# A change to a kernel

A Trainium2 kernel in raw Bass. Each change is traced through the code before it is run; then its result is given, and at the end why.

## The inputs

From the reference program:

~~~python
D_MODEL = 1024
BATCH = 1
SEQ = 1024
DEPTH = 1
ATT_HEADS = 8
ATT_KV_HEADS = 2
ATT_GROUP = ATT_HEADS // ATT_KV_HEADS
ATT_HEAD_DIM = 64
WINDOW = 128
ATT_BLOCK = 128
ROPE_THETA = 500000.0
ROPE_DIM = ATT_HEAD_DIM // 4
DN_HEADS = 4
DN_KEY_DIM = 128
DN_VAL_DIM = 128
DN_CONV = 4
DN_CHUNK = 64
ATT_Q_W = ATT_HEADS * ATT_HEAD_DIM
ATT_KV_W = ATT_KV_HEADS * ATT_HEAD_DIM
DN_QK_W = DN_HEADS * DN_KEY_DIM
DN_V_W = DN_HEADS * DN_VAL_DIM
DN_QKV_W = 2 * DN_QK_W + DN_V_W
MIX_W = ATT_Q_W + DN_V_W
IN_W = ATT_Q_W + 2 * ATT_KV_W + DN_QKV_W + DN_V_W + 2 * DN_HEADS
IN_SPLITS = (ATT_Q_W,
             ATT_Q_W + ATT_KV_W,
             ATT_Q_W + 2 * ATT_KV_W,
             ATT_Q_W + 2 * ATT_KV_W + DN_QKV_W,
             ATT_Q_W + 2 * ATT_KV_W + DN_QKV_W + DN_V_W,
             ATT_Q_W + 2 * ATT_KV_W + DN_QKV_W + DN_V_W + DN_HEADS)
PEER_HEADS = 8
PEER_KEYS = 128
PEER_EXPERTS = PEER_KEYS * PEER_KEYS
PEER_QDIM = 256
PEER_HALF = PEER_QDIM // 2
def setup_inputs(seed: int = 0):
    key = jax.random.key(seed)
    ks = jax.random.split(key, 17)
    f32 = jnp.float32
    def nrm(k, shape, scale):
        return jax.random.normal(k, shape, f32) * scale
    def gain(k, shape):
        return 1.0 + 0.02 * jax.random.normal(k, shape, f32)
    return {
        'x': nrm(ks[0], (BATCH, SEQ, D_MODEL), 1.0),
        'norm1_w': gain(ks[1], (DEPTH, D_MODEL)),
        'w_in': nrm(ks[2], (DEPTH, D_MODEL, IN_W), D_MODEL ** -0.5),
        'att_q_norm': gain(ks[3], (DEPTH, ATT_HEAD_DIM)),
        'att_k_norm': gain(ks[4], (DEPTH, ATT_HEAD_DIM)),
        'att_sinks': nrm(ks[5], (DEPTH, ATT_HEADS), 0.5),
        'dn_conv_w': nrm(ks[6], (DEPTH, DN_CONV, DN_QKV_W), DN_CONV ** -0.5),
        'dn_A_log': jnp.log(jax.random.uniform(ks[7], (DEPTH, DN_HEADS), f32, 1.0, 16.0)),
        'dn_dt_bias': 1.0 + 0.1 * jax.random.normal(ks[8], (DEPTH, DN_HEADS), f32),
        'dn_out_norm': gain(ks[9], (DEPTH, DN_VAL_DIM)),
        'w_out': nrm(ks[10], (DEPTH, MIX_W, D_MODEL), MIX_W ** -0.5),
        'norm2_w': gain(ks[11], (DEPTH, D_MODEL)),
        'peer_w_query': nrm(ks[12], (DEPTH, D_MODEL, PEER_HEADS * PEER_QDIM), D_MODEL ** -0.5),
        'peer_sub_keys1': nrm(ks[13], (DEPTH, PEER_KEYS, PEER_HALF), PEER_HALF ** -0.5),
        'peer_sub_keys2': nrm(ks[14], (DEPTH, PEER_KEYS, PEER_HALF), PEER_HALF ** -0.5),
        'peer_expert_down': nrm(ks[15], (DEPTH, PEER_EXPERTS, D_MODEL), D_MODEL ** -0.5),
        'peer_expert_up': nrm(ks[16], (DEPTH, PEER_EXPERTS, D_MODEL), PEER_HEADS ** -0.5),
    }
def setup_inputs(seed=0):
    import zlib
    import numpy as np
    out = dict(_drawn_inputs(seed))
    spreads = {}
    factors = {'att_q_norm': 6.416,
     'att_k_norm': 6.986,
     'att_sinks': 200.0,
     'dn_dt_bias': 37.891,
     'dn_out_norm': 9.298,
     'dn_A_log': 4.795,
     'norm2_w': 9.699}
    for name, (base, spread) in spreads.items():
        noise = np.random.default_rng([zlib.crc32(name.encode()), seed]).standard_normal(out[name].shape)
        drawn = base * np.exp(spread * noise) if base else spread * noise
        out[name] = jnp.asarray(drawn.astype(out[name].dtype))
    for name, factor in factors.items():
        out[name] = (out[name] * factor).astype(out[name].dtype)
    return out
~~~

## The kernel

This version passes the check below. Parts that the changes do not touch are left out, as marked.

~~~python
from contextlib import ExitStack
import numpy as np
import concourse.bass as bass
from concourse import mybir
F32 = mybir.dt.float32
U32 = mybir.dt.uint32
ALU = mybir.AluOpType
ACT = mybir.ActivationFunctionType
AX = mybir.AxisListType
P = 128
SEQ, D = 1024, 1024
TILES, KT = SEQ // P, D // P
AH, KVH, HD, ROPE = 8, 2, 64, 16
DH, DK, CONV = 4, 128, 4
QK_W = (AH + KVH) * HD
# ... lines 16 to 18 left out
IN_W = BETA0 + 2 * DH
CH = 512
N_IN, N_OUT, N_QRY = -(-IN_W // CH), D // CH, 4
CHUNKS = N_IN + N_OUT + N_QRY
PH, NKEY, TOPK = 8, 128, 16
SLOTS = PH * TOPK
EPS = 1e-6
LEVELS = 7
RING = 8
DOT_LEAD = 8
DIAG_LEAD = 4
HALF = SLOTS // 2
NW = 2
DIAGS = 16
NEG = -1e30
R_QK, R_DT, R_AL, R_SINK, R_DNW, R_N2 = 0, QK_W, QK_W + DH, QK_W + 2 * DH, QK_W + 2 * DH + AH, QK_W + 2 * DH + AH + DK
R_W = R_N2 + D
C_ID, C_ONE, C_TRI, C_LEV = 0, P, 2 * P, 3 * P
C_M0 = C_LEV + LEVELS * P
C_M1 = C_M0 + 2 * P
C_IOTA = C_M1 + 2 * P
C_EPS = C_IOTA + TOPK
# ... lines 41 to 47 stand in the diff
        self.sem, self.n = sem, n
    def upto(self, t, k):
        return t * self.n + k
def chunk_cols(c):
    return min(CH, IN_W - c * CH) if c < N_IN else CH
def build(nc, x_rope, weights, experts_down, experts_up, rows, cols, consts, out):
    with ExitStack() as ctx:
        def sb(name, shape, dt=F32):
            return ctx.enter_context(nc.sbuf_tensor(name, shape, dt))
        def sem(name):
            return ctx.enter_context(nc.semaphore(name))
        def steps(name, n):
            return Steps(sem(name), n)
# ... lines 61 to 67 left out
        hT = sb("hT", [P, KT, P])
        proj = sb("proj", [P, IN_W])
# ... lines 70 to 72 left out
        bufA = sb("bufA", [P, 2048])
        bufB = sb("bufB", [P, 2048])
        st = sb("st", [P, 96])
# ... lines 76 to 80 left out
        mix = sb("mix", [P, D])
        x2 = sb("x2", [P, D])
        h2 = sb("h2", [P, D])
        x2c = sb("x2c", [P, D])
# ... lines 85 to 91 stand in the diff
        gsum = sb("gsum", [P, 2, PH])
        idx = sb("idx", [P, SLOTS], U32)
        idxc = sb("idxc", [P, SLOTS], U32)
        idxu = sb("idxu", [P, SLOTS], U32)
        gatesc = sb("gatesc", [P, SLOTS])
        dots = sb("dots", [P, SLOTS])
        act_s = sb("act_s", [P, SLOTS])
        wgt = sb("wgt", [P, SLOTS])
        diag = sb("diag", [P, DIAGS, P])
        W = ctx.enter_context(nc.psum_tensor("W", [P, 6, 512], F32))
# ... lines 102 to 104 left out
        iota16 = cst[:, C_IOTA:C_IOTA + TOPK]
        eps = cst[:, C_EPS:C_EPS + 1]
        norm1 = col[:, K_N1:K_N1 + KT]
        convw = col[:, K_CONV:K_CONV + CONV * 12].rearrange("p (i b) -> p i b", i=CONV)
        keysT = col[:, K_KEYS:K_KEYS + 2 * NKEY].rearrange("p (s k) -> p s k", s=2)
# ... lines 110 to 120 left out
        qk = yflat[:, 0:QK_W]
        qk2 = yflat[:, QK_W:2 * QK_W].rearrange("p (n d) -> p n d", d=HD)
        rope_c = yflat[:, 2 * QK_W:2 * QK_W + 160].rearrange("p (n s e) -> p n s e", s=2, e=8)
        rope_s = ya[:, 0:2, 0:80].rearrange("p s (n e) -> p n s e", e=8)
        qs_s, ktok, o_sq = yb[:, 0:4, :], yb[:, 4:8, :], yb[:, 8:12, :]
        kd = ktok
        o_dn = ya[:, 0:4, :]
# ... lines 128 to 134 stand in the diff
        out_sb = mix
        def bank(b, n=4):
            return W[:, b, :].rearrange("p (n i) -> p n i", n=n)
        def flat(ap):
            return ap.rearrange("p a b -> p (a b)")
        def over_last(ap, n):
            return ap.unsqueeze(2).broadcast_to([P, ap.shape[1], n])
        def over_mid(ap, n):
            return ap.unsqueeze(1).broadcast_to([P, n, ap.shape[1]])
        consts_in = sem("consts_in")
        x_in = sem("x_in")
        w_in = [sem(f"w_in{i}") for i in range(NW)]
# ... lines 147 to 150 left out
        N1 = steps("norm1_step", 6)
        MM = steps("chunk_mm", CHUNKS)
        MV = steps("window_moved", 1)
        EV = steps("chunk_out", N_IN + N_QRY)
        AT = steps("att_step", 19)
        PT = steps("probs_t", 5)
        DN = steps("dn_step", 16)
        GT = steps("gate_step", 21)
        SG = steps("silu_gate", 1)
        CO = steps("core_step", 18)
        LV = steps("level_step", 4 * LEVELS)
        LM = steps("level_mask", LEVELS)
# ... lines 163 to 169 stand in the diff
        down_free = sem("down_free")
        gelu_done = sem("gelu_done")
        wgt_done = sem("wgt_done")
        diag_done = sem("diag_done")
        up_free = sem("up_free")
        out_ready = sem("out_ready")
        stored = sem("stored")
# ... lines 177 to 179 left out
        def interleaved(eng, segments, slots, lead=0, hand=lambda t: None, final=lambda u, t: None):
            assert len(segments) == len(SEG_SLOTS)
            for seg in segments:
                seg(0)
            hand(0)
            slots(0, 0, lead)
            final(None, 0)
            with eng.Fori(1, TILES) as t:
                k = lead
                for seg, n in zip(segments, SEG_SLOTS):
                    seg(t)
                    slots(t - 1, min(k, SLOTS), min(k + n, SLOTS))
                    k += n
                hand(t)
                slots(t, 0, lead)
                final(t - 1, t)
            slots(TILES - 1, lead, SLOTS)
            final(TILES - 1, None)
        @block.sync
        def _(sp):
# ... lines 200 to 218 stand in the diff
            for reg in (tile_no, late_no, down_no, up_no):
                pool.reg_mov(reg, DIAGS - RING if reg is up_no else 0)
            def wait_next(sem_, reg):
                pool.reg_add(reg, reg, 1)
                pool.wait_ge(consts_in, 48)
                pool.wait_ge(sem_, reg)
# ... lines 225 to 248 left out
        def _(pe):
            pe.wait_ge(consts_in, 48)
            pe.sem_inc(up_free, DIAGS)
            def chunk(t, c, dst, src):
                pe.wait_ge(w_in[c % NW], t * PER_W + 16 * (c // NW + 1))
                n = chunk_cols(c)
                wc = wring[:, c % NW, 0:KT * n].rearrange("p (k n) -> p k n", k=KT)
                for k in range(KT):
                    last = pe.matmul(dst[:, 0:n], src[:, k, :], wc[:, k, :], start=k == 0, stop=k == KT - 1)
                last.then_inc(MM.sem, 1)
            def transposes(dst, blocks):
                for j, b in enumerate(blocks):
                    last = pe.transpose(dst[:, j, :], b, ident)
# ... lines 262 to 280 stand in the diff
                    last = transposes(bank(2 + g), [proj[:, DN0 + P * b:DN0 + P * b + P]
                                                    for b in range(4 * g, 4 * g + 4)])
                last.then_inc(DN.sem, 1)
                pe.wait_ge(AT.sem, AT.upto(t, 8))
                transposes(bank(0), [flat(qk2[:, 2 * j:2 * j + 2, :]) for j in range(4)])
                pe.transpose(W[:, 1, 0:P], flat(qk2[:, AH:AH + KVH, :]), ident).then_inc(AT.sem, 1)
            def scores_seg(t):
                pe.wait_ge(AT.sem, AT.upto(t, 11))
# ... lines 289 to 294 left out
                last.then_inc(AT.sem, 1)
            def pv_seg(t):
                pe.wait_ge(AT.sem, AT.upto(t, 17))
# ... lines 298 to 309 left out
            def qk_norm_seg(t):
# ... lines 311 to 317 left out
            def decay_seg(t):
                pe.wait_ge(PT.sem, PT.upto(t, 5))
                pe.wait_ge(GT.sem, GT.upto(t, 14))
                pe.matmul(W[:, 0, 0:DH], tri, gs[:, 13, :], start=True, stop=True).then_inc(GT.sem, 1)
# ... lines 322 to 324 left out
            def core_a(t):
# ... lines 326 to 340 left out
            def level(m):
                def seg(t):
                    pe.wait_ge(LM.sem, LM.upto(t, m + 1))
                    if m:
                        pe.wait_ge(LV.sem, LV.upto(t, 4 * m))
                    else:
                        pe.wait_ge(CO.sem, CO.upto(t, 4))
                    for hh in range(DH):
                        last = pe.matmul(bank(2)[:, hh, :], lm[:, m % 2, hh, :], inv[:, hh, :], start=True, stop=True)
                    last.then_inc(LV.sem, 1)
                    pe.wait_ge(LV.sem, LV.upto(t, 4 * m + 2))
                    for hh in range(DH):
                        last = pe.matmul(bank(4)[:, hh, :], yy[:, hh, :], invT[:, hh, :], start=True, stop=True)
                    if m < LEVELS - 1:
                        for hh in range(DH):
                            last = pe.matmul(bank(3)[:, hh, :], invT[:, hh, :], yy[:, hh, :], start=True, stop=True)
                    last.then_inc(LV.sem, 1)
                return seg
            def core_b(t):
                pe.wait_ge(LV.sem, LV.upto(t, 4 * LEVELS))
# ... lines 361 to 367 left out
                    last = pe.matmul(bank(4)[:, hh, :], kd[:, hh, :], vn[:, hh, :], start=True, stop=True)
                last.then_inc(CO.sem, 1)
            def mix_seg(t):
# ... lines 371 to 405 stand in the diff
                if k0 == 0:
                    pe.wait_ge(handed_late, u + 1)
                for k in range(k0, k1):
                    pe.wait_ge(diag_done, u * SLOTS + k + 1)
                    pe.wait_ge(up_in[k % RING], u * PER_RING + 16 * (k // RING + 1))
                    for c in range(2):
                        last = pe.matmul(acc[:, c, :], diag[:, k % DIAGS, :],
                                         up_ring[:, k % RING, CH * c:CH * c + CH],
# ... lines 414 to 417 left out
        def _(act):
            act.wait_ge(consts_in, 48)
            act.activation(gs[:, 23, :], row[:, R_AL:R_AL + DH], ACT.Exp).then_inc(negA.sem, 1)
            def norm1_seg(t):
                if not isinstance(t, int):
                    act.wait_ge(idx_ready, t)
                act.wait_ge(x_in, t * 16 + 16)
                act.activation(h, xt[:, 0:D], ACT.Square, accum_out=st[:, 0:1]).then_inc(N1.sem, 1)
                act.wait_ge(N1.sem, N1.upto(t, 1))
                act.activation(st[:, 1:2], st[:, 0:1], ACT.Sqrt, bias=eps, scale=1.0 / D).then_inc(N1.sem, 1)
                act.wait_ge(N1.sem, N1.upto(t, 3))
                act.activation(h, xt[:, 0:D], ACT.Copy, scale=st[:, 2:3]).then_inc(N1.sem, 1)
# ... lines 430 to 446 stand in the diff
                    last = act.copy(cin[:, 4 * g:4 * g + 4, CONV - 1:], bank(2 + g))
                last.then_inc(DN.sem, 1)
                act.wait_ge(AT.sem, AT.upto(t, 9))
                act.copy(qT[:, :, :], bank(0)).then_inc(AT.sem, 1)
            def scores_seg(t):
                act.wait_ge(AT.sem, AT.upto(t, 16))
                for hh in range(AH):
                    act.activation(bufA[:, 256 * hh:256 * hh + 256], bufA[:, 256 * hh:256 * hh + 256], ACT.Exp,
                                   bias=st[:, 40 + hh:41 + hh], accum_out=st[:, 56 + hh:57 + hh])
                act.activation(st[:, 64:72], st[:, 48:56], ACT.Exp).then_inc(AT.sem, 1)
            def pv_seg(t):
# ... lines 458 to 461 left out
            def qk_norm_seg(t):
# ... lines 463 to 465 left out
                act.activation(yb[:, 0:8, :], ya[:, 0:8, :], ACT.Square).then_inc(DN.sem, 1)
                act.wait_ge(DN.sem, DN.upto(t, 12))
                act.activation(yb[:, 0:8, :], W[:, 2:4, :].rearrange("p b (n i) -> p (b n) i", n=4), ACT.Sqrt,
                               bias=eps).then_inc(DN.sem, 1)
# ... lines 470 to 472 left out
                act.copy(vtok, bank(5)).then_inc(SG.sem, 1)
            def decay_seg(t):
                act.wait_ge(GT.sem, GT.upto(t, 3))
                act.activation(gs[:, 3, :], gs[:, 2, :], ACT.Exp)
                act.activation(gs[:, 4, :], proj[:, BETA0:BETA0 + DH], ACT.Exp, scale=-1.0).then_inc(GT.sem, 1)
# ... lines 478 to 481 left out
                act.activation(gs[:, 17:20, :], gs[:, 14:17, :], ACT.Exp).then_inc(GT.sem, 1)
            def none(t):
                pass
            def level(m):
                def seg(t):
                    act.wait_ge(LV.sem, LV.upto(t, 4 * m + 1))
                    act.copy(yy[:, :, :], bank(2)).then_inc(LV.sem, 1)
                return seg
            def core_b(t):
                act.wait_ge(CO.sem, CO.upto(t, 7))
                act.copy(vn[:, :, :], bank(2)).then_inc(CO.sem, 1)
                act.wait_ge(CO.sem, CO.upto(t, 11))
                act.activation(o_sq, o_dn, ACT.Square).then_inc(CO.sem, 1)
                act.wait_ge(CO.sem, CO.upto(t, 13))
                act.activation(gs[:, 21, :], gs[:, 20, :], ACT.Sqrt, bias=eps, scale=1.0 / DK).then_inc(CO.sem, 1)
            def mix_seg(t):
                act.wait_ge(OU.sem, OU.upto(t, 1))
                for g in range(2):
                    last = act.copy(hT[:, 4 * g:4 * g + 4, :], bank(g))
                last.then_inc(OU.sem, 1)
            def norm2_seg(t):
                act.wait_ge(OU.sem, OU.upto(t, 3))
                act.activation(h, x2[:, :], ACT.Square, accum_out=st[:, 80:81]).then_inc(OU.sem, 1)
                act.wait_ge(OU.sem, OU.upto(t, 4))
                act.activation(st[:, 81:82], st[:, 80:81], ACT.Sqrt, bias=eps, scale=1.0 / D).then_inc(OU.sem, 1)
                act.wait_ge(OU.sem, OU.upto(t, 8))
# ... lines 508 to 526 stand in the diff
                    act.activation(act_s[:, k:k + 2], dots[:, k:k + 2], ACT.Gelu).then_inc(gelu_done, 1)
                    act.wait_ge(gelu_done, u * (SLOTS // 2) + k // 2 + 1)
                    for j in (k, k + 1):
                        act.activation(wgt[:, j:j + 1], act_s[:, j:j + 1], ACT.Copy,
                                       scale=gatesc[:, j:j + 1]).then_inc(wgt_done, 1)
                    act.wait_ge(wgt_done, u * SLOTS + k + 2)
                    for j in (k, k + 1):
# ... lines 534 to 547 stand in the diff
            def wait_before_max(stage, t, k):
                if isinstance(t, int):
                    dve.wait_ge(stage.sem, stage.upto(t, k))
                    return
                dve.reg_mul(level_reg, t, stage.n)
                dve.reg_add(level_reg, level_reg, k)
                dve.wait_ge(consts_in, 48)
                dve.wait_ge(stage.sem, level_reg)
# ... lines 556 to 559 left out
            dve.wait_ge(consts_in, 48)
            dve.wait_ge(negA.sem, 1)
            dve.tensor_scalar(gs[:, 22, :], gs[:, 23, :], -1.0, None, ALU.mult).then_inc(negA.sem, 1)
            dve.wait_ge(negA.sem, 2)
            dve.wait_ge(cleared, 4)
            def norm1_seg(t):
                dve.wait_ge(N1.sem, N1.upto(t, 2))
                dve.reciprocal(st[:, 2:3], st[:, 1:2]).then_inc(N1.sem, 1)
                dve.wait_ge(N1.sem, N1.upto(t, 5))
# ... lines 569 to 571 left out
                last.then_inc(N1.sem, 1)
            def none(t):
                pass
            def qk_seg(t):
                dve.wait_ge(AT.sem, AT.upto(t, 1))
                dve.tensor_reduce(st[:, 10:20], h[:, 0:QK_W].rearrange("p (n d) -> p n d", d=HD), AX.X,
                                  ALU.add).then_inc(AT.sem, 1)
                dve.wait_ge(AT.sem, AT.upto(t, 3))
                dve.reciprocal(st[:, 30:40], st[:, 20:30]).then_inc(AT.sem, 1)
                dve.wait_ge(AT.sem, AT.upto(t, 4))
                qk3 = qk.rearrange("p (n d) -> p n d", d=HD)
                dve.tensor_tensor(qk3, proj[:, 0:QK_W].rearrange("p (n d) -> p n d", d=HD),
                                  over_last(st[:, 30:40], HD), ALU.mult).then_inc(AT.sem, 1)
                dve.wait_ge(AT.sem, AT.upto(t, 5))
# ... lines 586 to 612 left out
            def softmax_seg(t):
# ... lines 614 to 632 left out
            def conv_seg(t):
# ... lines 634 to 652 left out
            def qk_norm_seg(t):
# ... lines 654 to 659 left out
            def decay_seg(t):
# ... lines 661 to 706 left out
            def core_a(t):
# ... lines 708 to 714 left out
                dve.tensor_tensor(lt, lt, bank(1), ALU.mult).then_inc(CO.sem, 1)
# ... lines 716 to 722 left out
                dve.tensor_tensor(rr, vb, ks_s, ALU.subtract).then_inc(CO.sem, 1)
                dve.tensor_tensor(kd, ktok, over_last(gs[:, 17, :], P), ALU.mult)
            def level(m):
                def seg(t):
                    if m < LEVELS - 1:
                        masked(t, m + 1).then_inc(LM.sem, 1)
                    dve.wait_ge(LV.sem, LV.upto(t, 4 * m + 3))
                    if m < LEVELS - 1:
                        dve.tensor_tensor(inv, inv, bank(3), ALU.subtract)
                    dve.tensor_tensor(invT, invT, bank(4), ALU.subtract).then_inc(LV.sem, 1)
                return seg
            def core_b(t):
                dve.wait_ge(CO.sem, CO.upto(t, 9))
                dve.tensor_tensor(o_dn, qs_s, bank(3), ALU.add)
                dve.tensor_tensor(state[:, :, :], state[:, :, :], over_last(gs[:, 18, :], P),
                                  ALU.mult).then_inc(CO.sem, 1)
                dve.wait_ge(CO.sem, CO.upto(t, 10))
                dve.tensor_tensor(state[:, :, :], state[:, :, :], bank(4), ALU.add).then_inc(CO.sem, 1)
                dve.wait_ge(CO.sem, CO.upto(t, 12))
                dve.tensor_reduce(gs[:, 20, :], o_sq, AX.X, ALU.add).then_inc(CO.sem, 1)
                dve.wait_ge(CO.sem, CO.upto(t, 14))
                dve.reciprocal(gs[:, 20, :], gs[:, 21, :]).then_inc(CO.sem, 1)
                dve.wait_ge(CO.sem, CO.upto(t, 15))
                dve.tensor_tensor(o_dn, o_dn, over_last(gs[:, 20, :], P), ALU.mult).then_inc(CO.sem, 1)
                dve.wait_ge(CO.sem, CO.upto(t, 16))
                dve.tensor_tensor(o_dn, o_dn, over_mid(dn_w, DH), ALU.mult).then_inc(CO.sem, 1)
                dve.wait_ge(CO.sem, CO.upto(t, 17))
                dve.tensor_tensor(mix[:, 512:D], flat(o_dn), proj[:, GATE0:BETA0], ALU.mult).then_inc(CO.sem, 1)
            def out_seg(t):
                dve.wait_ge(MM.sem, MM.upto(t, N_IN + N_OUT))
                dve.tensor_tensor(x2[:, :], xt[:, 0:D], flat(W[:, 2:4, :]), ALU.add).then_inc(OU.sem, 1)
            def norm2_seg(t):
                dve.wait_ge(OU.sem, OU.upto(t, 5))
                dve.reciprocal(st[:, 82:83], st[:, 81:82]).then_inc(OU.sem, 1)
                dve.wait_ge(OU.sem, OU.upto(t, 6))
# ... lines 758 to 846 stand in the diff
                    down = down_ring[:, k % RING, :]
                    dve.tensor_tensor_reduce(out=down, in0=down, in1=h2c[:, :], scale=1.0, scalar=0.0,
                                             op0=ALU.mult, op1=ALU.add, accum_out=dots[:, k:k + 1]).then_inc(down_free, 1)
            def hand(t):
                if not isinstance(t, int):
                    dve.wait_ge(down_free, t * SLOTS + RING)
                    dve.wait_ge(wgt_done, t * SLOTS)
                dve.wait_ge(idx_ready, t + 1)
                dve.tensor_copy(idxc[:, :], idx[:, :])
                dve.tensor_copy(idxu[:, 0:HALF], idx[:, 0:HALF])
                dve.tensor_copy(gatesc[:, :], flat(gates[:, :, :]))
                dve.tensor_copy(h2c[:, :], h2[:, :]).then_inc(handed, 1)
                dve.wait_ge(handed, t + 1)
            def final(u, t):
                if u is not None:
                    dve.wait_ge(up_free, u * SLOTS + DIAGS + SLOTS)
                    dve.tensor_tensor(out_sb[:, :], x2c[:, :], flat(acc[:, :, :]), ALU.add).then_inc(out_ready, 1)
                    dve.wait_ge(out_ready, u + 1)
                if t is not None:
                    dve.tensor_copy(idxu[:, HALF:SLOTS], idx[:, HALF:SLOTS])
                    dve.tensor_copy(x2c[:, :], x2[:, :]).then_inc(handed_late, 1)
            dve.sem_inc(down_free, RING)
            interleaved(dve, segments, slots, DOT_LEAD, hand, final)
def kernel(x, norm1_w, w_in, att_q_norm, att_k_norm, att_sinks, dn_conv_w, dn_A_log, dn_dt_bias, dn_out_norm,
# ... lines 871 to 884 left out
    def chunks(w):
        out_ = np.zeros((-(-w.shape[1] // CH), P, KT * CH), np.float32)
        for c in range(out_.shape[0]):
            part = w[:, c * CH:(c + 1) * CH]
# ... lines 889 to 911 left out
~~~

## The check

Each version is built for the chip and then run in the instruction-level simulator with its race detector on. The run must end, and the outputs must be finite and agree with the reference within bounds. A version can fail by a data race, a semaphore race, a deadlock, NaN or inf, wrong values, a read of memory that it has not written, or a refusal by the build. The simulator fills memory that was never written with NaN and refuses most reads of bytes that still belong to an earlier tile. The race detector takes semaphore waits and drains, with what follows from them, as order. Queue order serves between TensorE's matmuls and transposes, except in the row-tile case below; on another engine it does not order a compute instruction's write after an earlier compute instruction's read, whatever the distance. It also counts as data races, when nothing orders them, two engines on one PSUM bank and 32-partition quadrant, reads included; two matmuls from different row tiles of one tiling mode into one bank and quadrant; and two Pool instructions in which different Q7 cores both read or both write the same 16 partitions, the cores being counted from each operand's start partition. A wait on an engine's compute instruction covers its earlier compute instructions. Most reads of SBUF or PSUM bytes last written under another tensor's name are refused, padding included.

## Change 1, to the kernel above

~~~diff
--- before.py
+++ after.py
@@ -41,7 +41,8 @@
 C_W = C_EPS + 1
 K_N1, K_CONV, K_KEYS = 0, KT, KT + CONV * 12
 K_W = K_KEYS + 2 * NKEY
-SEG_SLOTS = [4, 6, 6, 4, 6, 4, 4, 4, 4] + [4] * LEVELS + [4, 4, 6, 2, 8, 6, 4, 4, 4, 4, 12]
+SEG_SLOTS = ([4, 2] + [4] * N_IN + [4, 6, 4, 4, 6, 4] + [2] * LEVELS + [4, 4, 2, 4, 4]
+             + [4] * N_QRY + [4, 8, 8, 2])
 assert sum(SEG_SLOTS) == SLOTS and all(n % 2 == 0 for n in SEG_SLOTS)
 class Steps:
     def __init__(self, sem, n):
@@ -85,7 +86,7 @@
         h2c = sb("h2c", [P, D])
         v16 = sb("v16", [P, 2 * PH, TOPK])
         i16 = sb("i16", [P, 2 * PH, TOPK], U32)
-        top = sb("top", [P, PH, TOPK])
+        top_s = sb("top_s", [P, PH, TOPK])
         sel = sb("sel", [P, PH, TOPK], U32)
         sab = sb("sab", [P, 2, SLOTS], U32)
         gates = sb("gates", [P, PH, TOPK])
@@ -128,7 +129,6 @@
         dec = proj[:, 0:512].rearrange("p (h i) -> p h i", h=DH)
         lm = proj[:, DN0:DN0 + 1024].rearrange("p (n h i) -> p n h i", n=2, h=DH)
         intra = proj[:, DN0 + 1024:DN0 + 1536].rearrange("p (h i) -> p h i", h=DH)
-        sc2 = proj[:, 0:2048].rearrange("p (n k) -> p n k", k=NKEY)
         sabf = mix[:, 0:256].rearrange("p (s m) -> p s m", s=2)
         pick = mix[:, 256:512].rearrange("p (s m) -> p s m", s=2)
         i16f = mix[:, 512:768].rearrange("p (n k) -> p n k", k=TOPK)
@@ -163,7 +163,8 @@
         OU = steps("out_step", 9)
         QT = steps("query_t", 2 * N_QRY)
         SC = steps("key_scores", N_QRY)
-        TK = steps("topk_step", 20)
+        TK = steps("topk_step", 15 * N_QRY)
+        SM = steps("gate_softmax", 4)
         idx_ready = sem("idx_ready")
         handed = sem("handed")
         handed_late = sem("handed_late")
@@ -200,19 +201,45 @@
             sp.dma_start(cst[:, :], consts).then_inc(consts_in, 16)
             sp.dma_start(row[:, :], rows.broadcast_to([P, R_W])).then_inc(consts_in, 16)
             sp.dma_start(col[:, :], cols).then_inc(consts_in, 16)
-            def loads(t):
+            counted = sp.alloc_register("counted")
+            def wait_apart(sem_, t, n, k):
+                if isinstance(t, int):
+                    sp.wait_ge(sem_, t * n + k)
+                    return
+                sp.reg_mul(counted, t, n)
+                sp.reg_add(counted, counted, k)
+                sp.wait_ge(consts_in, 48)
+                sp.wait_ge(sem_, counted)
+            def load_x(t):
                 tok = slice(0, P) if isinstance(t, int) else bass.ds(t * P, P)
-                if not isinstance(t, int):
-                    sp.wait_ge(OU.sem, OU.upto(t - 1, 3))
                 sp.dma_start(xt[:, :], x_rope[tok, :]).then_inc(x_in, 16)
-                for c in range(CHUNKS):
-                    if not (isinstance(t, int) and c < NW):
+            def load_chunks(t, chunks, first=False):
+                for c in chunks:
+                    if not first:
                         sp.wait_ge(MM.sem, MM.upto(t, c - NW + 1))
                     n = chunk_cols(c)
                     sp.dma_start(wring[:, c % NW, 0:KT * n], weights[c, :, 0:KT * n]).then_inc(w_in[c % NW], 16)
-            loads(0)
-            with sp.Fori(1, TILES) as t:
-                loads(t)
+            def next_tile(t):
+                wait_apart(OU.sem, t, OU.n, 3)
+                load_x(t + 1)
+                load_chunks(t + 1, range(NW))
+            def store_before(t):
+                u = t - 1
+                tok = slice(u * P, u * P + P) if isinstance(u, int) else bass.ds(u * P, P)
+                wait_apart(out_ready, t, 1, 0)
+                sp.dma_start(out[tok, :], out_sb[:, :]).then_inc(stored, 16)
+                sp.wait_ge(stored, u * 16 + 16)
+            load_x(0)
+            load_chunks(0, range(NW), first=True)
+            load_chunks(0, range(NW, CHUNKS))
+            next_tile(0)
+            with sp.Fori(1, TILES - 1) as t:
+                load_chunks(t, range(NW, CHUNKS))
+                next_tile(t)
+                store_before(t)
+            load_chunks(TILES - 1, range(NW, CHUNKS))
+            store_before(TILES - 1)
+            store_before(TILES)
         @block.gpsimd
         def _(pool):
             tile_no, late_no, down_no, up_no = (pool.alloc_register(n) for n in ("tile_no", "late_no", "down_no", "up_no"))
@@ -262,19 +289,18 @@
                 return last
             def norm1_seg(t):
                 if not isinstance(t, int):
-                    pe.wait_ge(TK.sem, TK.upto(t - 1, 4))
+                    pe.wait_ge(idx_ready, t)
                 pe.wait_ge(N1.sem, N1.upto(t, 4))
                 transposes(bank(0), [h[:, P * j:P * j + P] for j in range(4)])
                 transposes(bank(1), [h[:, P * j:P * j + P] for j in range(4, 8)]).then_inc(N1.sem, 1)
-            def proj_a(t):
-                pe.wait_ge(N1.sem, N1.upto(t, 6))
-                for c in range(3):
-                    chunk(t, c, W[:, 2 + c, :], hT)
-            def proj_b(t):
-                for c in range(3, N_IN):
+            def project(c):
+                def seg(t):
+                    if c == 0:
+                        pe.wait_ge(N1.sem, N1.upto(t, 6))
                     if c >= 4:
                         pe.wait_ge(EV.sem, EV.upto(t, c - 3))
                     chunk(t, c, W[:, 2 + c % 4, :], hT)
+                return seg
             def transpose_seg(t):
                 pe.wait_ge(EV.sem, EV.upto(t, N_IN))
                 for g in range(3):
@@ -371,35 +397,40 @@
                 pe.wait_ge(CO.sem, CO.upto(t, 18))
                 transposes(bank(0), [mix[:, P * j:P * j + P] for j in range(4)])
                 transposes(bank(1), [mix[:, P * j:P * j + P] for j in range(4, 8)]).then_inc(OU.sem, 1)
-            def out_seg(t):
-                pe.wait_ge(OU.sem, OU.upto(t, 2))
-                for c in range(2):
+            def project_out(c):
+                def seg(t):
+                    pe.wait_ge(OU.sem, OU.upto(t, 2))
                     chunk(t, N_IN + c, W[:, 2 + c, :], hT)
+                return seg
             def norm2_seg(t):
                 pe.wait_ge(OU.sem, OU.upto(t, 7))
                 transposes(bank(0), [h2[:, P * j:P * j + P] for j in range(4)])
                 transposes(bank(1), [h2[:, P * j:P * j + P] for j in range(4, 8)]).then_inc(OU.sem, 1)
-            def query_mm(t):
-                pe.wait_ge(OU.sem, OU.upto(t, 9))
-                for c in range(N_QRY):
-                    chunk(t, N_IN + N_OUT + c, W[:, 2 + c, :], hT)
-            def key_seg(t):
-                for c in range(N_QRY):
-                    pe.wait_ge(EV.sem, EV.upto(t, N_IN + c + 1))
-                    if c >= 2:
-                        pe.wait_ge(QT.sem, QT.upto(t, 2 * c - 2))
-                    transposes(bank(c % 2), [bufA[:, CH * c + P * j:CH * c + P * j + P]
-                                             for j in range(4)]).then_inc(QT.sem, 1)
-                    pe.wait_ge(QT.sem, QT.upto(t, 2 * c + 2))
-                    for j in range(4):
-                        last = pe.matmul(W[:, 2 + c, P * j:P * j + P], bufB[:, CH * c + P * j:CH * c + P * j + P],
-                                         keysT[:, j % 2, :], start=True, stop=True)
-                    last.then_inc(SC.sem, 1)
+            def query(c):
+                def seg(t):
+                    if c < N_QRY:
+                        pe.wait_ge(OU.sem, OU.upto(t, 9))
+                        chunk(t, N_IN + N_OUT + c, W[:, 2 + c, :], hT)
+                    if c > 0:
+                        keys(t, c - 1)
+                return seg
+            def keys(t, c):
+                pe.wait_ge(EV.sem, EV.upto(t, N_IN + c + 1))
+                if c >= 2:
+                    pe.wait_ge(QT.sem, QT.upto(t, 2 * c - 2))
+                transposes(bank(c % 2), [bufA[:, CH * c + P * j:CH * c + P * j + P]
+                                         for j in range(4)]).then_inc(QT.sem, 1)
+                pe.wait_ge(QT.sem, QT.upto(t, 2 * c + 2))
+                for j in range(4):
+                    last = pe.matmul(W[:, 2 + c, P * j:P * j + P], bufB[:, CH * c + P * j:CH * c + P * j + P],
+                                     keysT[:, j % 2, :], start=True, stop=True)
+                last.then_inc(SC.sem, 1)
             def none(t):
                 pass
-            segments = [norm1_seg, proj_a, proj_b, transpose_seg, scores_seg, pv_seg, qk_norm_seg, decay_seg,
-                        core_a] + [level(m) for m in range(LEVELS)] + [
-                        core_b, mix_seg, out_seg, norm2_seg, query_mm, key_seg, none, none, none, none, none]
+            segments = [none, norm1_seg] + [project(c) for c in range(N_IN)] + [
+                transpose_seg, scores_seg, pv_seg, qk_norm_seg, decay_seg, core_a] + [
+                level(m) for m in range(LEVELS)] + [core_b, mix_seg, project_out(0), project_out(1), norm2_seg] + [
+                query(c) for c in range(N_QRY + 1)] + [none, none, none]
             def slots(u, k0, k1):
                 if k0 == k1:
                     return
@@ -430,17 +461,18 @@
             def copy_chunk(t, c, dst, src):
                 act.wait_ge(MM.sem, MM.upto(t, c + 1))
                 act.copy(dst, src).then_inc(EV.sem, 1)
-            def proj_a(t):
-                for c in range(2):
-                    copy_chunk(t, c, proj[:, CH * c:CH * c + CH], W[:, 2 + c, :])
-            def proj_b(t):
-                act.wait_ge(EV.sem, EV.upto(t, 2))
-                act.activation(h[:, 0:QK_W], proj[:, 0:QK_W], ACT.Square).then_inc(AT.sem, 1)
-                act.wait_ge(AT.sem, AT.upto(t, 2))
-                act.activation(st[:, 20:30], st[:, 10:20], ACT.Sqrt, bias=eps, scale=1.0 / HD).then_inc(AT.sem, 1)
-                for c in range(2, N_IN):
+            def project(c):
+                def seg(t):
+                    if c == 2:
+                        act.wait_ge(EV.sem, EV.upto(t, 2))
+                        act.activation(h[:, 0:QK_W], proj[:, 0:QK_W], ACT.Square).then_inc(AT.sem, 1)
+                    if c == 3:
+                        act.wait_ge(AT.sem, AT.upto(t, 2))
+                        act.activation(st[:, 20:30], st[:, 10:20], ACT.Sqrt, bias=eps,
+                                       scale=1.0 / HD).then_inc(AT.sem, 1)
                     n = chunk_cols(c)
                     copy_chunk(t, c, proj[:, CH * c:CH * c + n], W[:, 2 + c % 4, 0:n])
+                return seg
             def transpose_seg(t):
                 act.wait_ge(DN.sem, DN.upto(t, 2))
                 for g in range(3):
@@ -508,19 +540,21 @@
                 for g in range(2):
                     last = act.copy(hT[:, 4 * g:4 * g + 4, :], bank(g))
                 last.then_inc(OU.sem, 1)
-            def query_out(t):
-                for c in range(N_QRY):
-                    copy_chunk(t, N_IN + N_OUT + c, bufA[:, CH * c:CH * c + CH], W[:, 2 + c, :])
-            def key_seg(t):
-                for c in range(N_QRY):
-                    act.wait_ge(QT.sem, QT.upto(t, 2 * c + 1))
-                    act.copy(bufB[:, CH * c:CH * c + CH], W[:, c % 2, :]).then_inc(QT.sem, 1)
+            def query(c):
+                def seg(t):
+                    if c < N_QRY:
+                        copy_chunk(t, N_IN + N_OUT + c, bufA[:, CH * c:CH * c + CH], W[:, 2 + c, :])
+                    if c > 0:
+                        act.wait_ge(QT.sem, QT.upto(t, 2 * c - 1))
+                        act.copy(bufB[:, CH * c - CH:CH * c], W[:, (c - 1) % 2, :]).then_inc(QT.sem, 1)
+                return seg
             def gate_exp(t):
-                act.wait_ge(TK.sem, TK.upto(t, 10))
-                act.activation(gates[:, :, :], gates[:, :, :], ACT.Exp).then_inc(TK.sem, 1)
-            segments = [norm1_seg, proj_a, proj_b, transpose_seg, scores_seg, pv_seg, qk_norm_seg, decay_seg,
-                        none] + [level(m) for m in range(LEVELS)] + [
-                        core_b, mix_seg, none, norm2_seg, query_out, key_seg, none, none, gate_exp, none, none]
+                act.wait_ge(SM.sem, SM.upto(t, 1))
+                act.activation(gates[:, :, :], gates[:, :, :], ACT.Exp).then_inc(SM.sem, 1)
+            segments = [none, norm1_seg] + [project(c) for c in range(N_IN)] + [
+                transpose_seg, scores_seg, pv_seg, qk_norm_seg, decay_seg, none] + [
+                level(m) for m in range(LEVELS)] + [core_b, mix_seg, none, none, norm2_seg] + [
+                query(c) for c in range(N_QRY + 1)] + [none, gate_exp, none]
             def slots(u, k0, k1):
                 for k in range(k0, k1, 2):
                     act.wait_ge(down_free, u * SLOTS + RING + k + 2)
@@ -534,14 +568,7 @@
                         act.wait_ge(up_free, u * SLOTS + j + 1)
                         act.activation(diag[:, j % DIAGS, :], ident, ACT.Copy,
                                        scale=wgt[:, j:j + 1]).then_inc(diag_done, 1)
-            def finish(u, t):
-                if u is None:
-                    return
-                tok = slice(u * P, u * P + P) if isinstance(u, int) else bass.ds(u * P, P)
-                act.wait_ge(out_ready, u + 1)
-                act.dma_start(out[tok, :], out_sb[:, :]).then_inc(stored, 16)
-                act.wait_ge(stored, u * 16 + 16)
-            interleaved(act, segments, slots, DIAG_LEAD, final=finish)
+            interleaved(act, segments, slots, DIAG_LEAD)
         @block.vector
         def _(dve):
             level_reg = dve.alloc_register("level_reg")
@@ -758,89 +785,100 @@
                 dve.scalar_tensor_tensor(out=h2[:, :], in0=x2[:, :], scalar=st[:, 82:83], in1=norm2,
                                          op0=ALU.mult, op1=ALU.mult).then_inc(OU.sem, 1)
             s_in = flat(W[:, 2:6, :]).rearrange("p (n k) -> p n k", k=NKEY)
-            def top_a(t):
-                for n in range(2 * PH):
-                    if n % 4 == 0:
-                        wait_before_max(SC, t, n // 4 + 1)
-                    last = dve.max(v16[:, n, 0:8], s_in[:, n, :])
-                last.then_inc(TK.sem, 1)
-                wait_before_max(TK, t, 1)
-                for n in range(2 * PH):
-                    last = dve.match_replace(sc2[:, n, :], v16[:, n, 0:8], s_in[:, n, :], -3e38)
-                last.then_inc(TK.sem, 1)
-            def top_b(t):
-                wait_before_max(TK, t, 2)
-                for n in range(2 * PH):
-                    last = dve.max(v16[:, n, 8:16], sc2[:, n, :])
-                last.then_inc(TK.sem, 1)
-                for n in range(2 * PH):
-                    last = dve.max_index(i16[:, n, 0:8], v16[:, n, 0:8], s_in[:, n, :])
-                last.then_inc(TK.sem, 1)
-                wait_before_max(TK, t, 3)
-                for n in range(2 * PH):
-                    last = dve.max_index(i16[:, n, 8:16], v16[:, n, 8:16], sc2[:, n, :])
-                last.then_inc(TK.sem, 1)
-            cand = bufA[:, :].rearrange("p (n a b) -> p n a b", a=TOPK, b=TOPK)
-            cand2 = bufA[:, :].rearrange("p (n c) -> p n c", n=PH)
-            left = proj[:, 0:2048].rearrange("p (n c) -> p n c", n=PH)
-            v_h = v16[:, :, :].rearrange("p (n s) k -> p n s k", s=2)
-            def top_c(t):
-                dve.wait_ge(TK.sem, TK.upto(t, 5))
-                for n in range(PH):
-                    last = dve.tensor_tensor(cand[:, n], over_last(v_h[:, n, 0, :], TOPK),
-                                             over_mid(v_h[:, n, 1, :], TOPK), ALU.add)
-                last.then_inc(TK.sem, 1)
-                wait_before_max(TK, t, 6)
-                for n in range(PH):
-                    last = dve.max(top[:, n, 0:8], cand2[:, n, :])
-                last.then_inc(TK.sem, 1)
-                wait_before_max(TK, t, 7)
-                for n in range(PH):
-                    last = dve.match_replace(left[:, n, :], top[:, n, 0:8], cand2[:, n, :], -3e38)
-                last.then_inc(TK.sem, 1)
-            def top_d(t):
-                wait_before_max(TK, t, 8)
-                for n in range(PH):
-                    last = dve.max(top[:, n, 8:16], left[:, n, :])
-                last.then_inc(TK.sem, 1)
-                dve.wait_ge(TK.sem, TK.upto(t, 9))
-                dve.tensor_tensor(gates[:, :, :], top[:, :, :], over_last(top[:, :, 0], TOPK),
-                                  ALU.subtract).then_inc(TK.sem, 1)
-                for n in range(PH):
-                    dve.max_index(sel[:, n, 0:8], top[:, n, 0:8], cand2[:, n, :])
-                for n in range(PH):
-                    dve.max_index(sel[:, n, 8:16], top[:, n, 8:16], left[:, n, :])
-                dve.wait_ge(TK.sem, TK.upto(t, 11))
-                dve.tensor_reduce(gsum[:, 0, :], gates[:, :, :], AX.X, ALU.add).then_inc(TK.sem, 1)
-                dve.wait_ge(TK.sem, TK.upto(t, 12))
-                dve.reciprocal(gsum[:, 1, :], gsum[:, 0, :])
-                dve.tensor_scalar(sab[:, 0, :], flat(sel[:, :, :]), 4, None, ALU.logical_shift_right)
-                dve.tensor_scalar(sab[:, 1, :], flat(sel[:, :, :]), TOPK - 1, None, ALU.bitwise_and).then_inc(TK.sem, 1)
-            def top_e(t):
-                dve.wait_ge(TK.sem, TK.upto(t, 13))
-                dve.tensor_tensor(gates[:, :, :], gates[:, :, :], over_last(gsum[:, 1, :], TOPK), ALU.mult)
-                dve.tensor_copy(sabf[:, :, :], sab[:, :, :])
-                dve.tensor_copy(i16f[:, :, :], i16[:, :, :]).then_inc(TK.sem, 1)
-                i_h = i16f[:, :, :].rearrange("p (n s) k -> p n s k", s=2)
-                own = bufB[:, :].rearrange("p (m k) -> p m k", k=TOPK)
-                for s in range(2):
-                    dve.wait_ge(TK.sem, TK.upto(t, 14 + 3 * s))
-                    dve.tensor_tensor(own, over_last(sabf[:, s, :], TOPK), over_mid(iota16, SLOTS),
-                                      ALU.is_equal).then_inc(TK.sem, 1)
-                    dve.wait_ge(TK.sem, TK.upto(t, 15 + 3 * s))
-                    for n in range(PH):
-                        last = dve.tensor_tensor(own[:, TOPK * n:TOPK * n + TOPK, :], own[:, TOPK * n:TOPK * n + TOPK, :],
-                                                 over_mid(i_h[:, n, s, :], TOPK), ALU.mult)
-                    last.then_inc(TK.sem, 1)
-                    dve.wait_ge(TK.sem, TK.upto(t, 16 + 3 * s))
-                    last = dve.tensor_reduce(pick[:, s, :], own, AX.X, ALU.add)
-                    last.then_inc(TK.sem, 1)
-                dve.wait_ge(TK.sem, TK.upto(t, 20))
-                dve.scalar_tensor_tensor(out=idx[:, :], in0=pick[:, 0, :], scalar=float(NKEY), in1=pick[:, 1, :],
-                                         op0=ALU.mult, op1=ALU.add).then_inc(idx_ready, 1)
-            segments = [norm1_seg, none, qk_seg, transpose_seg, softmax_seg, conv_seg, qk_norm_seg, decay_seg,
-                        core_a] + [level(m) for m in range(LEVELS)] + [
-                        core_b, none, out_seg, norm2_seg, none, none, top_a, top_b, lambda t: (top_c(t), top_d(t)), top_e, none]
+            def top(c):
+                items, heads = range(4 * c, 4 * c + 4), range(2 * c, 2 * c + 2)
+                sc2 = proj[:, 0:512].rearrange("p (n k) -> p n k", n=4)
+                left = proj[:, 512:1024].rearrange("p (n k) -> p n k", n=2)
+                own = proj[:, 1024:2048].rearrange("p (s m k) -> p s m k", s=2, k=TOPK)
+                cand = bufA[:, CH * c:CH * c + CH].rearrange("p (n a b) -> p n a b", a=TOPK, b=TOPK)
+                sums = bufA[:, CH * c:CH * c + CH].rearrange("p (n k) -> p n k", n=2)
+                mine = slice(2 * TOPK * c, 2 * TOPK * c + 2 * TOPK)
+                v_h = v16[:, 4 * c:4 * c + 4, :].rearrange("p (n s) k -> p n s k", s=2)
+                i_h = i16f[:, 4 * c:4 * c + 4, :].rearrange("p (n s) k -> p n s k", s=2)
+                def seg(t):
+                    def after(k):
+                        wait_before_max(TK, t, 15 * c + k)
+                    wait_before_max(SC, t, c + 1)
+                    for n in items:
+                        last = dve.max(v16[:, n, 0:8], s_in[:, n, :])
+                    last.then_inc(TK.sem, 1)
+                    after(1)
+                    for j, n in enumerate(items):
+                        last = dve.match_replace(sc2[:, j, :], v16[:, n, 0:8], s_in[:, n, :], -3e38)
+                    last.then_inc(TK.sem, 1)
+                    after(2)
+                    for j, n in enumerate(items):
+                        last = dve.max(v16[:, n, 8:16], sc2[:, j, :])
+                    last.then_inc(TK.sem, 1)
+                    for n in items:
+                        dve.max_index(i16[:, n, 0:8], v16[:, n, 0:8], s_in[:, n, :])
+                    after(3)
+                    for j, n in enumerate(items):
+                        last = dve.max_index(i16[:, n, 8:16], v16[:, n, 8:16], sc2[:, j, :])
+                    last.then_inc(TK.sem, 1)
+                    for j in range(2):
+                        last = dve.tensor_tensor(cand[:, j], over_last(v_h[:, j, 0, :], TOPK),
+                                                 over_mid(v_h[:, j, 1, :], TOPK), ALU.add)
+                    last.then_inc(TK.sem, 1)
+                    after(5)
+                    for j, n in enumerate(heads):
+                        last = dve.max(top_s[:, n, 0:8], sums[:, j, :])
+                    last.then_inc(TK.sem, 1)
+                    after(6)
+                    for j, n in enumerate(heads):
+                        last = dve.match_replace(left[:, j, :], top_s[:, n, 0:8], sums[:, j, :], -3e38)
+                    last.then_inc(TK.sem, 1)
+                    after(7)
+                    for j, n in enumerate(heads):
+                        last = dve.max(top_s[:, n, 8:16], left[:, j, :])
+                    last.then_inc(TK.sem, 1)
+                    for j, n in enumerate(heads):
+                        dve.max_index(sel[:, n, 0:8], top_s[:, n, 0:8], sums[:, j, :])
+                    after(8)
+                    for j, n in enumerate(heads):
+                        last = dve.max_index(sel[:, n, 8:16], top_s[:, n, 8:16], left[:, j, :])
+                    last.then_inc(TK.sem, 1)
+                    dve.wait_ge(TK.sem, TK.upto(t, 15 * c + 9))
+                    dve.tensor_scalar(sab[:, 0, mine], flat(sel[:, 2 * c:2 * c + 2, :]), 4, None,
+                                      ALU.logical_shift_right)
+                    dve.tensor_scalar(sab[:, 1, mine], flat(sel[:, 2 * c:2 * c + 2, :]), TOPK - 1, None,
+                                      ALU.bitwise_and).then_inc(TK.sem, 1)
+                    dve.wait_ge(TK.sem, TK.upto(t, 15 * c + 10))
+                    dve.tensor_copy(sabf[:, :, mine], sab[:, :, mine])
+                    dve.tensor_copy(i16f[:, 4 * c:4 * c + 4, :], i16[:, 4 * c:4 * c + 4, :]).then_inc(TK.sem, 1)
+                    dve.wait_ge(TK.sem, TK.upto(t, 15 * c + 11))
+                    for s_ in range(2):
+                        last = dve.tensor_tensor(own[:, s_], over_last(sabf[:, s_, mine], TOPK),
+                                                 over_mid(iota16, 2 * TOPK), ALU.is_equal)
+                    last.then_inc(TK.sem, 1)
+                    dve.wait_ge(TK.sem, TK.upto(t, 15 * c + 12))
+                    for s_ in range(2):
+                        for j in range(2):
+                            part = own[:, s_, TOPK * j:TOPK * j + TOPK, :]
+                            last = dve.tensor_tensor(part, part, over_mid(i_h[:, j, s_, :], TOPK), ALU.mult)
+                    last.then_inc(TK.sem, 1)
+                    dve.wait_ge(TK.sem, TK.upto(t, 15 * c + 13))
+                    for s_ in range(2):
+                        last = dve.tensor_reduce(pick[:, s_, mine], own[:, s_], AX.X, ALU.add)
+                    last.then_inc(TK.sem, 1)
+                    dve.wait_ge(TK.sem, TK.upto(t, 15 * c + 14))
+                    dve.scalar_tensor_tensor(out=idx[:, mine], in0=pick[:, 0, mine], scalar=float(NKEY),
+                                             in1=pick[:, 1, mine], op0=ALU.mult, op1=ALU.add).then_inc(TK.sem, 1)
+                return seg
+            def gate_seg(t):
+                dve.tensor_tensor(gates[:, :, :], top_s[:, :, :], over_last(top_s[:, :, 0], TOPK),
+                                  ALU.subtract).then_inc(SM.sem, 1)
+                dve.wait_ge(SM.sem, SM.upto(t, 2))
+                dve.tensor_reduce(gsum[:, 0, :], gates[:, :, :], AX.X, ALU.add).then_inc(SM.sem, 1)
+                dve.wait_ge(SM.sem, SM.upto(t, 3))
+                dve.reciprocal(gsum[:, 1, :], gsum[:, 0, :]).then_inc(SM.sem, 1)
+                dve.wait_ge(SM.sem, SM.upto(t, 4))
+                dve.tensor_tensor(gates[:, :, :], gates[:, :, :], over_last(gsum[:, 1, :], TOPK),
+                                  ALU.mult).then_inc(idx_ready, 1)
+            segments = [none, norm1_seg, none, none, none, qk_seg, none, none,
+                        transpose_seg, softmax_seg, conv_seg, qk_norm_seg, decay_seg, core_a] + [
+                level(m) for m in range(LEVELS)] + [core_b, none, none, out_seg, norm2_seg] + [
+                none, none] + [top(c) for c in range(N_QRY)] + [gate_seg, none]
             def slots(u, k0, k1):
                 for k in range(k0, k1):
                     dve.wait_ge(down_in[k % RING], u * PER_RING + 16 * (k // RING + 1))
~~~

### Trace

1. Hunks in order.
 - `SEG_SLOTS` is re-cut.
 - `top` becomes `top_s`, and the wide `sc2` view of `proj` goes.
 - `TK` has 15*4 steps, and `SM` with 4 steps is new.
 - SP gets `wait_apart`, a split load order and the output store.
 - PE splits projection, output and query work by chunk, with `keys` one behind; its norm1 waits `idx_ready`.
 - ACT splits likewise and `gate_exp` moves to `SM`. Its `finish`, holding the store and the `stored` wait, is removed.
 - DVE replaces `top_a` to `top_e` with `top(c)` and `gate_seg`. Scratch sits in `proj`, `bufA` and `mix`.

2. Slot counts. IN_W = 512+256+1536+512+8 = 2824, so N_IN = 6. The sum is 6+24+28+14+18+16+22 = 128, over 2+6+6+7+5+4+4 = 34 entries. PE has 1+1+6+6+7+5+5+3 = 34, ACT 2+6+6+7+5+5+3 = 34, DVE 8+6+7+5+8 = 34. The assertions hold.

3. Can the re-cut segments block each other? ACT `project(3)` at position 5 waits AT 2. DVE `qk_seg`, also at position 5, waits AT 1 from ACT `project(2)` at position 4. In the loop, before every segment but the last, DVE has run 8 more slots than PE and ACT 4 more, and `up_free` starts at 16. The leads are as before, and no cycle appears.

4. Query and key banks. PE `query(1)` writes bank 3, then `keys(0)` waits EV N_IN+1, transposes into bank 0 (QT 1), waits QT 2 and writes bank 2 (SC 1). ACT `query(1)` copies bank 3, waits QT 1 and copies bank 0. For c=2, QT 2 proves bank 0 drained before its reuse; for c=3, QT 4 does so for bank 1. The last trip, `query(4)`, has `keys(3)` only, and QT ends at 8. While DVE `top(0)` reads bank 2, PE works in banks 0, 1 and 3 to 5. The next tile's writes to banks 2 to 5 follow `pe.wait_ge(idx_ready, t)`, which comes after all DVE reads.

5. `top(c)` steps: max 1, replace 2, max 3, index 4, cand 5, max 6, replace 7, max 8, index 9, `sab` 10, copies 11, compare 12, multiply 13, reduce 14, `idx` 15. Every `after(k)` names the producer of what follows. The cand add has no wait of its own, but `after(3)` covers `v16`. Its overwrite of `bufA` chunk c follows `wait_before_max(SC, t, c + 1)`, a PE increment later than PE's transposes of that chunk. The `i16` read at step 10 lies behind the wait for 9. `own` is 2*32*16 = 1024 columns and fits 1024:2048. Its reuse in `top(c+1)` follows a wait for 15(c+1)+1, past the reduce at 15c+14. These counts close.

6. `proj` as scratch. The earlier uses (`dec`, `lm`, `intra`) end before CO 18, and DVE reaches `top(0)` behind `MM` and `OU` waits that descend from it. The next tile's `act.copy` into `proj` waits MM, and that matmul stands behind PE's `idx_ready` wait.

7. `gate_seg`: `top_s` is complete at TK 60, and the wait for step 9 of `top(3)` already covers its last writer. The increments go 1 DVE, 2 ACT, 3 DVE, 4 DVE, each awaited in turn. `idx_ready` comes from an instruction after the awaited steps; the final `idx` write is earlier on the same engine and so covered. `hand` waits for it before copying.

8. SP loads. `next_tile(t)` waits OU 9t+3, so x2 has consumed `xt`. The chunk waits for tile t+1 are MM 12(t+1)-1 and 12(t+1), the last users of ring halves 0 and 1. The loop runs t=1..6. Afterwards `load_chunks(7, ...)` supplies the last tile, and stores 6 and 7 follow. No load is missing or doubled.

9. Can the store deadlock SP? `store_before(t)` waits `out_ready` t, which DVE raises in `final(t-1, t)`. That needs PE's slots of tile t-1, finished within iteration t. None of it needs chunks 2 and up of tile t+1, so SP gets free.

10. The removed block carried two waits: `out_ready`, and `act.wait_ge(stored, u * 16 + 16)`. `out_sb = mix`, so every later write of `mix` needs `stored`. Middle trip, t=3: SP stores tile 2, executes `sp.wait_ge(stored, u * 16 + 16)` at 48, and only then issues chunks 2 to 5 of tile 4. PE waits `w_in` for those, and the mixing results of tile 4 depend on them. Hence `mix[:, 512:D]` in `core_b`, the `top` scratch and `final(3, 4)` all follow the store of tile 2. The mid-loop case is closed by the chunk loads.

11. Does that chain reach the last write? Iteration t=7 ends with `final(6, 7)`: DVE writes `out_sb` and `out_ready` becomes 7. SP, having issued `load_chunks(TILES - 1, range(NW, CHUNKS))` already, runs `store_before(7)`: wait for 7, DMA reading `out_sb`, wait `stored` 112. After it SP issues only `store_before(8)`, with no load and no increment toward an engine.

12. DVE then runs `slots(TILES - 1, lead, SLOTS)` and `final(TILES - 1, None)`. Its only guard is `dve.wait_ge(up_free, u * SLOTS + DIAGS + SLOTS)`, with u=7: 896+16+128 = 1040. Then `dve.tensor_tensor(out_sb[:, :], x2c[:, :], ...)` overwrites `mix`. Does `up_free` carry `stored`? PE's slots wait `handed_late`, `diag_done` and `up_in`. ACT's `diag_done` comes from slots that wait `down_free`, `gelu_done`, `wgt_done` and `up_free`. Formerly ACT had waited `stored` 112 before issuing these, which put that wait into `diag_done`, then `up_free`. Now `interleaved(act, segments, slots, DIAG_LEAD)` has no final. The pool's body is partly left out but unchanged; in the old version ACT owned the store, and no printed line outside SP waits `stored`.

13. Is there another edge from that DMA to DVE? Its weight loads were all issued earlier, `x_in` likewise. The store of tile 6's rows is shown here to have landed, and its source to have been read, only when `stored` reaches its full count; the Trainium skill's "DMA: Bandwidth & Descriptors" has a dependent access wait for that count. So the DMA of tile 6's rows reads `mix` with nothing ordering it before the DVE write of tile 7's result. About 120 slots of work lie between, so values would probably survive, but elapsed time is not an order.

14. Weighing. Counts, scratch and banks close, and no space, dtype or operand fault appears. The remaining fault is the unordered pair on `out_sb` at the tail, present on every schedule because the edge is missing. A data race report on `mix` is expected; the residual doubt is an unseen pool wait.

Verdict before the run: it fails with a data race (chance of passing: 7 in 100).

### Result

The version failed with a data race.

~~~text
RaceCondition: Single-core race (core 0)
WRITE(mix) without proper synchronization with prior op READ(mix) that updates stored to 112, but this WRITE only waited on stored >= 96. The prior op is SDMA packets on HWDGE queue of SP (qSPDynamicHW) engines 0,1,2,3,4,5,6,7,8,9,10,11,12,13,14,15 (#113 on engine 0).
Prior Instruction I-193 :  SP DMACopy wait:S[out_ready]>=7 out=[dt.float32@out_set+786432:[[1024, 128], [1, 1024]]] in=[dt.float32@mix_set:[[1024, 128], [1, 1024]]] queue=qSPDynamicHW mode=Copy oob_is_err=True cce_op=AluOpType.bypass single_packet=False ant_dge_precooked=True  update:S[stored]+=16
Current Instruction I-9343 : DVE TensorTensor wait:S[up_free]>=1040 out=[dt.float32@mix_set:[[1024, 128], [1, 1024]]] in=[dt.float32@x2c_set:[[1024, 128], [1, 1024]], dt.float32@acc_set:[[1024, 128], [1, 1024]]] op=AluOpType.add  update:S[out_ready]++1
~~~

## Trying a fix

Step 12 found this fault: the DVE add I-9343, whose printed wait is `up_free` 1040, writes `mix` beside SP's store I-193, which raises `stored` to 112. Only 96 was covered. The repair must order DVE behind 112 before the last write; step 10 covers the middle trips.

~~~diff
--- before.py
+++ after.py
@@ -898,4 +898,6 @@
             def final(u, t):
                 if u is not None:
+                    if t is None:
+                        dve.wait_ge(stored, u * 16)
                     dve.wait_ge(up_free, u * SLOTS + DIAGS + SLOTS)
                     dve.tensor_tensor(out_sb[:, :], x2c[:, :], flat(acc[:, :, :]), ALU.add).then_inc(out_ready, 1)
~~~

At the tail u is 7, so DVE waits for `stored` 112, the full count of tile 6's store, before it overwrites `mix`. No deadlock follows: that store needs only `out_ready` 7, already raised. The increments to 128 come from the store that waits `out_ready` 8, after the new wait, so no semaphore race arises. The wait is a constant and takes no register. The reported write is nearly the last work, so little can hide behind it. Chance of passing: 95 in 100.

The patched version gave wrong values.

~~~text
output 0 (1, 1024, 1024): relative error 5.447e-01 (under 2e-2 is asked for); farthest at (0, 143, 503): -26.09004783630371 for 29.571331024169922
~~~

### A second try, on top of the first

The first fault is gone: no race on `mix` is reported, and a value fault that it hid now shows. Token 143 lies in tile 1, tokens 128 to 255. `next_tile(0)` calls `load_x(t + 1)` with the integer 1, but `load_x` kept `tok = slice(0, P) if isinstance(t, int)`, right only while 0 was the sole integer passed. Tile 1 is thus computed from tile 0's rows and stored as rows 128 to 255. Inside the loop t + 1 is an expression, so tiles 2 to 7 load correctly. One unrelated tile in eight gives a relative error near sqrt(2/8) = 0.5, close to 5.447e-01. The change set it off by peeling `next_tile(0)`. The slice must follow t; `store_before` already does that, and the integer tests in `wait_apart` and `norm1_seg` hold.

~~~diff
--- before.py
+++ after.py
@@ -212,5 +212,5 @@
                 sp.wait_ge(sem_, counted)
             def load_x(t):
-                tok = slice(0, P) if isinstance(t, int) else bass.ds(t * P, P)
+                tok = slice(t * P, t * P + P) if isinstance(t, int) else bass.ds(t * P, P)
                 sp.dma_start(xt[:, :], x_rope[tok, :]).then_inc(x_in, 16)
             def load_chunks(t, chunks, first=False):
~~~

The integer calls are `load_x(0)` and `load_x(1)`, which now read rows 0 to 127 and 128 to 255; the loop supplies tiles 2 to 7. No wait, count or buffer changes, so the order that the last run passed stays as it was. The size of the error fits one wrong tile. The residual risk is a smaller value fault in other tiles, masked by tile 1, but the slot counts, scratch columns and index slices recount cleanly. Chance of passing: 96 in 100.

The patched version passed the check.

The first patched run no longer reported the race, and the last one shows that the new row slice cures the wrong values. The patched version was not run on a chip. Both faults are cured and the split loads stay; only the tail's last add gains a wait. ACT could instead take it before its tail slots (not run). "so little can hide behind it" was false: a value fault from tile 1's load was hidden. The slice was not run without the wait.

## Why change 1 failed

An engine's write may overwrite the source of a DMA only when it is ordered after that DMA's completion, here by the DMA's full count, through its own wait or a chain of waits; the message asks for 112, and the Trainium skill's DMA page agrees that only the full semaphore count shows completion. In the original kernel, ACT's `finish` held `act.wait_ge(stored, u * 16 + 16)` before tile 7's remaining diagonals, which carried the order to DVE through `diag_done` and `up_free`.

The second fault has its own rule: a row slice must follow the tile number for each integer that a caller passes. The original `loads` received only one integer, 0.

For the store, nothing guarantees the order on a chip either. About 120 slots separate the two accesses, so damage from this race is unclear (not run).

The trace in hindsight. The forecast of a data race was right. Steps 11 and 12 decided it, by following the store into the peeled tail and finding the wait lost with ACT's `finish`.

Step 8 is false: "No load is missing or doubled". Tile 0's rows are loaded twice and tile 1's never. Step 14's "The remaining fault" and its claim of no operand fault fall with it.

Step 5's "`i16` read at step 10" belongs to the copies, step 11. Step 7's "complete at TK 60" names a later count than is needed: the last write of `top_s` is counted at 45+8 = 53. Step 12's "before issuing these" omits four: `slots(t, 0, lead)` preceded `final`.

The result settles step 14's doubt about an unseen pool wait.

To carry over. When a store and its completion wait move to another engine, follow the wait into the peeled last iteration, where no later load carries it to the next writer of the buffer. When a helper is newly called with another Python integer, recheck each `isinstance(t, int)` branch that assumed 0.
